# A change to a kernel

A Trainium2 kernel in raw Bass. Each change is traced through the code before it is run; then its result is given, and at the end why.

## The inputs

From the reference program:

~~~python
D_MODEL = 1024
BATCH = 1
SEQ = 1024
DEPTH = 1
CTX_LEN = 256
GRID_W = 64
EPS = 1e-6
N_MOD = 6
A_WIDTH = D_MODEL
A_GROUPS = 8
A_GROUP_DIM = A_WIDTH // A_GROUPS
A_CHUNK = 128
B_HEADS = 4
B_DK = D_MODEL // 2 // B_HEADS
B_DV = D_MODEL // B_HEADS
B_QK_WIDTH = B_HEADS * B_DK
B_V_WIDTH = B_HEADS * B_DV
GATE_RANK = 16
GATE_TEMP = 16.0
GLA_CHUNK = 64
D_FF = ((8 * D_MODEL // 3 + 255) // 256) * 256
IN_SIZES = (A_WIDTH, A_WIDTH, B_QK_WIDTH, B_QK_WIDTH, B_V_WIDTH, B_V_WIDTH,
            GATE_RANK, GATE_RANK, D_MODEL, D_MODEL)
_first_inputs = first_inputs
_narrow_inputs = first_inputs
LRU_WIDTH = D_MODEL
LRU_HEADS = 16
LRU_BLOCK = LRU_WIDTH // LRU_HEADS
CONV_WIDTH = 4
CONV_LEFT = 2
RGLRU_C = 8.0
N_DIR = 2
N_HEADS = 16
N_KV_HEADS = 4
HEAD_DIM = 64
GROUP = N_HEADS // N_KV_HEADS
WINDOW = 128
BLOCK = 128
D_FF_2 = ((8 * D_MODEL // 3 + 255) // 256) * 256
N_BRANCH = 2
Q_W = N_HEADS * HEAD_DIM
KV_W = N_KV_HEADS * HEAD_DIM
NEG_INF = -1e30
def setup_inputs(seed=0):
    out = dict(first_inputs(seed))
    for name, value in second_inputs(seed + 1).items():
        if name != "x":
            out[name + "_2"] = value
    return out
def setup_inputs(seed=0):
    import zlib
    import numpy as np
    out = dict(_drawn_inputs(seed))
    spreads = {}
    factors = {'b_alpha_f': 7.525,
     'b_alpha_b': 5.873,
     'b_gate_2': 33.739,
     'lru_ba_2': 61.502,
     'lru_bx_2': 42.102,
     'attn_sink_2': 8.0}
    for name, (base, spread) in spreads.items():
        noise = np.random.default_rng([zlib.crc32(name.encode()), seed]).standard_normal(out[name].shape)
        drawn = base * np.exp(spread * noise) if base else spread * noise
        out[name] = __import__('jax').numpy.asarray(drawn.astype(out[name].dtype))
    for name, factor in factors.items():
        out[name] = (out[name] * factor).astype(out[name].dtype)
    return out
~~~

## The kernel

This version passes the check below. Parts that the changes do not touch are left out, as marked.

~~~python
from contextlib import ExitStack
import numpy as np
import concourse.bass as bass
from concourse import mybir
F = mybir.dt.float32
R = mybir.dt.float32r
I32 = mybir.dt.int32
ALU = mybir.AluOpType
ACT = mybir.ActivationFunctionType
AX = mybir.AxisListType
T = 1024
TC = 256
# ... lines 13 to 16 left out
NT = 4
# ... lines 18 to 24 left out
    def up(self):
        self.n += 1
        self.ends[self.engine] = self.now()
        return self.sem, self.step
    def at(self, k):
        return self.sem, (self.base + k * self.step if k > 0 else 0)
    def now(self):
        return self.at(self.n)
class Plan:
    pass
# ... lines 35 to 37 left out
    def wait_ge(self, sem, value):
        if self.seen.get(id(sem), 0) < value:
            self.seen[id(sem)] = value
            self.engine.wait_ge(sem, value)
# ... lines 42 to 46 left out
        self.bank_free, self.mm, self.ev = [], None, None
        self.kind, self.dst, self.off, self.scale = "plain", None, 0, 1.0
        self.starts, self.turned_before, self.split_before = False, None, None
        self.slot, self.slot_free = 0, []
        self.vq, self.vq_free, self.tr, self.tc, self.turn_free = 0, [], None, None, []
def weight_order():
    order = [("al", 0)]
# ... lines 54 to 69 left out
    order = []
# ... lines 71 to 76 left out
def beside(n_fill, work, rate, due=0.0):
    order, at = [], 0
    for j in range(n_fill):
        order.append(("fill", j))
        due += rate
        while due >= 1:
            due -= 1
            if at < len(work):
                order.append(work[at])
                at += 1
    return order + work[at:]
def program(nc, D, out):
    pe, ac, dv, po, sp = nc.tensor, nc.scalar, nc.vector, nc.gpsimd, nc.sync
    PEW, ACW, DVW, POW, SPW = Waiter(pe), Waiter(ac), Waiter(dv), Waiter(po), Waiter(sp)
# ... lines 91 to 93 left out
    def sig(engine, name):
        if spare[engine]:
            return spare[engine].pop()
        step = 16 if engine in ("in", "out") else 1
        made["sems"] += 1
        return Sig(nc.alloc_semaphore(f"{engine}_{name}_{made['sems']}"), step, engine, ends)
    def retire(*sigs):
        for s in sigs:
            s.base, s.n, s.planned = s.base + s.n * s.step, 0, 0
            spare[s.engine].append(s)
    top = ExitStack()
    count = [0]
    def alloc(stack, shape, dt, name):
        count[0] += 1
        return stack.enter_context(nc.sbuf_tensor(f"s_{name}{count[0]}", shape, dt))
    def scratch(name, shape, dt=F):
        return nc.dram_tensor("d_" + name, shape, dt, kind="Internal").ap()
    XH = alloc(top, [128, 8, T], R, "xh")
    XL = alloc(top, [128, 8, T], R, "xl")
# ... lines 113 to 116 left out
    ACC = alloc(top, [128, T], F, "acc")
    RB = alloc(top, [128, T], F, "rb")
    ident = alloc(top, [128, 128], F, "ident")
    ones = alloc(top, [128, 128], F, "ones")
    MOD = alloc(top, [128, 48], F, "mod")
    MODC = alloc(top, [128, 16], F, "modc")
    VEC = alloc(top, [128, 240], F, "vec")
# ... lines 124 to 131 left out
    B = [top.enter_context(nc.psum_tensor(f"p_{i}", [128, 512], F)) for i in range(8)]
    V = {}
    at = 0
    for name, n in VECTORS:
        V[name] = at
        at += n
    def vec(name, m):
        return VEC[:, V[name] + m:V[name] + m + 1]
    w_in = [sig("in", f"weight_in{s}") for s in range(NS)]
    w_hi, w_lo = sig("ac", "weight_high"), sig("dv", "weight_low")
    mm = sig("pe", "product")
# ... lines 143 to 145 left out
    stored = [sig("out", f"stored{s}") for s in range(NT)]
    split_hi = sig("ac", "high_part")
    acown, dvown = sig("ac", "own"), sig("dv", "own")
# ... lines 149 to 153 left out
    slot_free = [[] for _ in range(NT)]
    ring = [0]
    written = {}
    XT = [None, None]
# ... lines 158 to 162 left out
        for _ in range(n):
# ... lines 164 to 166 left out
    order = weight_order()
# ... lines 168 to 199 left out
        p.mm = mm.at(more("mm"))
        return p
    def frees(p, engine):
        p.ev = (evA if engine == "A" else evD).at(more("ev" + engine))
        bank_free[p.bank] = [p.ev]
    def products_pe(jobs, mids=None):
        n, c = jobs[0].n, jobs[0].half * jobs[0].n
        H, L = jobs[0].x
        for k in range(8):
            if mids and k in mids:
                mids[k]()
            for t in jobs[0].ready[k]:
                PEW.wait_ge(*t)
            for p in jobs:
                w, o = p.i % NW, B[p.bank][:, 0:n]
                wh, wl = WH[:, w, k * 128:k * 128 + 128], WL[:, w, k * 128:k * 128 + 128]
                if k == 0:
                    for t in p.bank_free:
                        PEW.wait_ge(*t)
                    PEW.wait_ge(*w_hi.at(p.i + 1))
                    PEW.wait_ge(*w_lo.at(p.i + 1))
                pe.matmul(o, wh, H[:, k, c:c + n], start=(k == 0), stop=False)
                pe.matmul(o, wh, L[:, k, c:c + n], start=False, stop=False)
                last = pe.matmul(o, wl, H[:, k, c:c + n], start=False, stop=(k == 7))
                if k == 7:
                    last.then_inc(*mm.up())
# ... lines 226 to 235 left out
        slot_free[s] = [t]
        written.setdefault(key, []).append(t)
        written.setdefault(key[0], []).append(t)
    VF = [ACC[:, 0:512], ACC[:, 512:1024], RB[:, 0:512], RB[:, 512:1024]]
    def plan_fill(items, banks, turn_bank, parts, vf_free):
        jobs, turns, before, first_turn = [], 0, None, planned["tr"]
        def plan_turn(b):
            b.turn_free = bank_free[turn_bank]
            b.tr, b.tc = tr.at(more("tr")), tc.at(more("tc"))
            bank_free[turn_bank] = [b.tc]
            b.slot = take()
            b.slot_free = slot_free[b.slot]
            store_planned(b.slot, (b.key, b.m))
        for name, m, ctx, kind, dst, key, scale, off in items:
            ps = parts(ctx)
            for col, half, n, x, ready in ps:
                p = job(name, m, banks[len(jobs) % len(banks)], col, n, half, x, ready)
                frees(p, "D" if kind == "split" else "A")
                p.kind, p.dst, p.key, p.scale, p.off = kind, dst, key, scale, off
                p.starts = (col == ps[0][0])
                if before is not None and before.kind == "turned":
                    plan_turn(before)
                    p.turned_before = before
                p.split_before = before if before is not None and before.kind == "split" else None
                if kind == "split":
                    p.hi = split_hi.due()
                    p.slot, p.slot_free = take_slot()
                    store_planned(p.slot, (key, m))
                    p.slot2, p.slot2_free = take_slot()
                    store_planned(p.slot2, (key, m))
                elif kind == "turned":
                    p.vq = turns % 4
                    p.vq_free = vf_free if turns < 4 else [tr.at(first_turn + turns - 3)]
                    turns += 1
                else:
                    p.slot = take()
                    p.slot_free = slot_free[p.slot]
                    store_planned(p.slot, (key, m))
                jobs.append(p)
                before = p
            used[p.i] = p.mm
        return jobs
    def fill_pe(p, turn_bank):
        products_pe([p])
        b = p.turned_before
        if b:
            PEW.wait_ge(*b.ev)
# ... lines 283 to 285 left out
            for c in range(b.n // 128):
                last = pe.transpose(B[turn_bank][:, c * 128:c * 128 + 128], VF[b.vq][:, c * 128:c * 128 + 128], ident[:])
# ... lines 288 to 317 left out
        dv.scalar_tensor_tensor(out=TMP[:, p.slot2, 0:p.n].bitcast(R), in0=B[p.bank][:, 0:p.n], scalar=p.scale, in1=TMP[:, p.slot, 0:p.n],
                                op0=ALU.mult, op1=ALU.subtract).then_inc(*evD.up())
# ... lines 320 to 350 left out
    def ended(*outs):
        return [ends[e] for e in ("pe", "ac", "dv", "po") if e in ends] + [s.now() for s in outs]
    def stage0():
# ... lines 354 to 356 left out
        AD = alloc(p0, [128, 2, 2048], F, "ad")
# ... lines 358 to 362 left out
        ad_in = [sig("in", f"ad{k}") for k in range(2)]
        silu = sig("ac", "silu_c")
        ada = sig("pe", "ada")
        squares, added = sig("ac", "squares"), sig("dv", "squares_added")
# ... lines 367 to 380 left out
        which = {"c": 0, 0: 1, 1: 2}
# ... lines 382 to 518 left out
            dv.tensor_scalar(BG2[:, :], VEC[:, V["bg"] + 8:V["bg"] + 16], 0.5, None, ALU.mult).then_inc(*const.up())
# ... lines 520 to 574 left out
        DG = alloc(p1, [128, 2, 512], F, "dg")
        cmask = alloc(p1, [128, 512], F, "cmask")
        cb = alloc(p1, [128, 1024], F, "cb")
# ... lines 578 to 618 left out
        items = [("k", 3, True, "plain", dK, "k", 1.0, 0)]
        items += [("vv", m, True, "turned", dV, "v", 1.0, 0) for m in range(8)]
        items += [("q", m, False, "plain", dQ, "q", scale_q, TC) for m in range(4)]
        jobs = plan_fill(items, [0, 1, 2], 3, parts, [x_lo.at(24)])
        units = [(d, h, part) for d in range(2) for h in range(4) for part in range(3)]
        steps = beside(len(jobs), [("side", s) for s in range(33)], 1)
# ... lines 625 to 767 left out
        gone = ended(*d_out)
# ... lines 769 to 787 left out
        b_in, k_in, q_in, v_in, am_in = (sigs2("in", n) for n in ("gate", "key", "query", "value", "mask"))
# ... lines 789 to 797 left out
        parts = lambda ctx: [(TC, 0, 512, (XH, XL), XT[0]), (TC + 512, 1, 512, (XH, XL), XT[1])]
        old_banks = [list(t) for t in bank_free]
        items = [("v", m, False, "turned", dVm, "vm", 1.0, TC) for m in range(8)]
        items += [("u", m, False, "plain", dU, "u", 1.0, TC) for m in range(8)] + [("r", m, False, "plain", dR, "r", 1.0, TC) for m in range(8)]
        jobs = plan_fill(items, [0, 1], TB, parts, [tr.at(planned["tr"])])
# ... lines 803 to 811 left out
        work = a[:2]
        for x in range(2, len(a) + 2):
            work += ([a[x]] if x < len(a) else []) + ([b[x - 2]] if x - 2 < len(b) else [])
        steps = beside(len(jobs), [("scan", w) for w in work], 98 / 48)
# ... lines 816 to 822 left out
        last = {6: old_banks[6], 7: old_banks[7]}
# ... lines 824 to 1048 left out
        gone = ended()
# ... lines 1050 to 1070 left out
        biased, ready = sig("dv", "biased"), sig("dv", "mlp_out")
        squares, scaled = sig("ac", "head_squares"), sig("dv", "heads_scaled")
        parts = lambda ctx: [(TC, 0, 512, (XH, XL), XT[0]), (TC + 512, 1, 512, (XH, XL), XT[1])]
        mix_free = [bank_free[3], bank_free[4]]
        items = [("ga", m, False, "plain", dGA, "ga", 1.0, TC) for m in range(8)]
        items += [("gb", m, False, "plain", dGB, "gb", 1.0, TC) for m in range(8)]
        jobs = plan_fill(items, [0, 1], 2, parts, [])
        work = []
# ... lines 1079 to 1084 left out
        steps = beside(len(jobs), work, 57 / 30)
# ... lines 1086 to 1245 left out
        gone = ended(*mo_out)
# ... lines 1247 to 1252 left out
    sq, sumP, sumD = sig("ac", "square"), sig("po", "squares_summed"), sig("dv", "squares_summed")
# ... lines 1254 to 1260 left out
    def plan_square(m, h, src, total):
        s = Plan()
        s.m, s.h, s.src, s.sq = m, h, src, sq.due()
        s.slot = None
        s.sum = s.sq
        if m:
            s.slot, s.free = take_slot()
            s.sum = total.due()
            slot_free[s.slot] = [s.sum]
        return s
    def square_act(s, acc, free, scale=1.0):
        ACW.wait_ge(*s.src)
        c = slice(512 * s.h, 512 * s.h + 512)
        if s.slot is None:
            for t in free:
                ACW.wait_ge(*t)
            ac.activation(acc[:, c], RES[:, s.m, c], ACT.Square, scale=scale).then_inc(*sq.up())
        else:
            for t in s.free:
                ACW.wait_ge(*t)
            ac.activation(TMP[:, s.slot, :], RES[:, s.m, c], ACT.Square, scale=scale).then_inc(*sq.up())
    def square_pool(s, before):
        if s.slot is not None:
            a = ACC[:, 512 * s.h:512 * s.h + 512]
# ... lines 1285 to 1293 stand in the diff
    def columns_pe(acc, h, total, at):
        PEW.wait_ge(*total)
# ... lines 1296 to 1300 left out
    def diagonal_dve(o, r, ready):
        DVW.wait_ge(*ready)
        dv.tensor_tensor(o.rearrange("p (c t) -> p c t", c=4), ident[:, :].rearrange("p (o t) -> p o t", o=1).to_broadcast([128, 4, 128]),
                         r.rearrange("p (c o) -> p c o", o=1).to_broadcast([128, 4, 128]), ALU.mult).then_inc(*diag.up())
# ... lines 1305 to 1309 left out
    def sums_pe(c):
        columns_pe(ACC, c.h, c.total, 0)
        bank_free[6 + c.h] = [c.rooted]
# ... lines 1313 to 1356 left out
    def norm_dve(n, scale, shift, hook=None):
# ... lines 1358 to 1391 left out
        merged = sig("dv", "merged")
# ... lines 1393 to 1405 left out
        last = [wa[-2][2][1].mm, wa[-1][2][1].mm]
# ... lines 1407 to 1409 left out
        last = [wb[-2][2][1].mm, wb[-1][2][1].mm]
# ... lines 1411 to 1413 left out
        for pairs, key, src in ((wa, "ga", dGA), (wb, "gb", dGB)):
# ... lines 1415 to 1519 left out
        pairs = plan_pairs(name)
        arrived, squares, ready = [], {}, {}
# ... lines 1522 to 1532 left out
        s0 = plan_sums(0, squares[(7, 0)].sum)
# ... lines 1534 to 1612 left out
    def ffn(one, two, gate_first, gain, ready, late, acc_free, rb_scale, hooks):
        events, done, f_token, f_free = [], {}, {}, [None] * 4
        last_x = [None, None]
        sums, sums2 = {}, {}
# ... lines 1617 to 1683 left out
        def second_pe(e):
            for j in e.js:
                o = B[j.bank][:, :]
                for x, (i, t) in enumerate(zip(e.tiles, e.g)):
# ... lines 1688 to 1696 left out
                    last = pe.matmul(o, wl, xh, start=False, stop=(x == 1))
# ... lines 1698 to 1729 left out
        def dve_():
            hooks.start_dve()
            for e in events:
# ... lines 1733 to 1735 left out
                if e.kind == "first":
                    y, c = TMP[:, e.slot, :], slice(512 * e.h, 512 * e.h + 512)
                    DVW.wait_ge(*e.u.mm)
                    DVW.wait_ge(*e.g.ev)
                    dv.tensor_tensor(y, B[e.u.bank][:, :], y, ALU.mult).then_inc(*evD.up())
                    DVW.wait_ge(*e.hi)
                    dv.tensor_tensor(FL[:, e.s, c], y, FH[:, e.s, c].bitcast(F), ALU.subtract).then_inc(*f_lo.up())
                else:
                    for j in e.js:
                        y = RES[:, j.m, 512 * j.h:512 * j.h + 512]
                        DVW.wait_ge(*j.mm)
# ... lines 1747 to 1753 stand in the diff
        def pool_():
            for e in events:
                for j in (e.js if e.kind == "second" and e.last else []):
                    s = sums[(j.m, j.h)]
                    square_pool(s, sums[(j.m - 1, j.h)].sum if j.m else s.sq)
        hooks.sums, hooks.sums2 = sums, sums2
# ... lines 1760 to 1765 left out
        hooks.ended = ended()
# ... lines 1767 to 1825 left out
            dv.tensor_tensor(FN[:, :], VEC[:, V["fin1"]:V["fin1"] + 8], VEC[:, V["nm2"]:V["nm2"] + 8], ALU.mult).then_inc(*gains.up())
# ... lines 1827 to 1834 left out
                dv.scalar_tensor_tensor(out=x, in0=x, scalar=vec("fin1", i), in1=B[6 + h][:, :], op0=ALU.mult, op1=ALU.mult).then_inc(*scaled.up())
# ... lines 1836 to 1857 left out
        k.done = lambda: retire(gains, factors, scaled, *out2)
# ... lines 1859 to 1870 left out
            dv.scalar_tensor_tensor(out=x, in0=x, scalar=vec("nfin", i), in1=B[6 + h][:, :], op0=ALU.mult, op1=ALU.mult).then_inc(*scaled.up())
# ... lines 1872 to 1898 left out
    def stage5(k, gone):
# ... lines 1900 to 1911 left out
        parts = lambda which: halves if which == "both" else halves[:1]
        items = []
        for m in range(1, 8):
# ... lines 1915 to 1923 stand in the diff
        softplus, decay = sig("ac", "softplus"), sig("dv", "decay")
        padded, conv_read, conv = sig("dv", "padded"), sig("dv", "u_read"), sig("dv", "conv")
        b_hi, b_lo, u_hi, u_lo = sig("ac", "gate_weights_high"), sig("dv", "gate_weights_low"), sig("ac", "u_high"), sig("dv", "u_low")
        g_mm, gate = sig("pe", "gate_product"), sig("ac", "gate")
        z_gate, log_a, tanh, exp_a = sig("ac", "z_gate"), sig("dv", "log_decay"), sig("ac", "tanh"), sig("ac", "decay")
        gated, root, drive = sig("dv", "gated"), sig("ac", "beta_root"), sig("dv", "drive")
        gelu, scan, merged, m_out = sig("ac", "gelu"), sig("dv", "scan"), sig("dv", "merged"), sig("out", "merged")
        work = [[("load", 0)], [], [("conv_a", 0)], [("conv_b", 0)], []]
        for m in range(8):
            n = m + 1 if m < 7 else None
# ... lines 1934 to 1940 stand in the diff
        Ig = [RES[:, 4, :], RES[:, 5, :]]
# ... lines 1942 to 1955 stand in the diff
        def old_res(wait):
            for s in k.out2:
                wait(*s.at(2))
        def sp_():
# ... lines 1960 to 1962 left out
            SPW.wait_ge(*padded.at(1))
# ... lines 1964 to 2011 left out
        def lru_act(op):
# ... lines 2013 to 2021 left out
            elif op[0] == "gates":
# ... lines 2023 to 2026 left out
                for w in range(2):
                    for h in range(2):
                        n = 8 * m + 4 * d + 2 * w + h
                        ACW.wait_ge(*g_mm.at(n + 1))
                        ac.activation((Rg if w == 0 else Ig)[d][:, h * 512:h * 512 + 512], B[4 + n % 4][:, :], ACT.Sigmoid,
                                      bias=vec("lba" if w == 0 else "lbx", 8 * d + m)).then_inc(*gate.up())
# ... lines 2033 to 2088 left out
                dv.tensor_scalar(UC, UP[:, 0:T], vec("cw", 4 * m), None, ALU.mult).then_inc(*dvown.up())
                for c in (1, 2):
                    DVW.wait_ge(*dvown.now())
                    dv.scalar_tensor_tensor(out=UC, in0=UP[:, c:c + T], scalar=vec("cw", 4 * m + c), in1=UC, op0=ALU.mult, op1=ALU.add).then_inc(*dvown.up())
            elif op[0] == "conv_b":
                DVW.wait_ge(*dvown.now())
                dv.scalar_tensor_tensor(out=UC, in0=UP[:, 3:3 + T], scalar=vec("cw", 4 * m + 3), in1=UC, op0=ALU.mult, op1=ALU.add).then_inc(*conv_read.up())
                DVW.wait_ge(*conv_read.at(m + 1))
                dv.tensor_scalar(UC, UC, vec("cb", m), None, ALU.add).then_inc(*conv.up())
# ... lines 2098 to 2127 left out
        def dve_():
# ... lines 2129 to 2137 left out
            dv.tensor_tensor(s2, s2, s1, ALU.add).then_inc(*dvown.up())
            DVW.wait_ge(*dvown.now())
            dv.tensor_scalar(SPL[:, :], s2, -8.0, None, ALU.mult).then_inc(*decay.up())
            dv.memset(UP[:], 0.0).then_inc(*padded.up())
# ... lines 2142 to 2147 left out
        def pool_():
# ... lines 2149 to 2152 left out
            for what, w in steps:
                if what == "fill":
# ... lines 2155 to 2164 stand in the diff
        act_()
# ... lines 2166 to 2187 stand in the diff
        units = [(blk, pair, kv) for blk in range(8) for pair in range(2) for kv in range(2)]
        n_units = len(units)
# ... lines 2190 to 2199 stand in the diff
        ready = {"second": (TC + 512, 1, 512, (XH, XL), XT[1]), "new first": (TC, 0, 512, (XH, XL), new[0])}
        items = [("z1b", m, "second", "tanh", dZ1, "z1b", 1.0, TC) for m in range(8)]
# ... lines 2202 to 2208 stand in the diff
            steps += ([("unit", u)] if u >= 0 else []) + [("fill", j) for j in range(16) if places[j] == u]
        def span(u):
            blk = units[u][0]
            k0, k1 = max(0, blk - 1), min(8, blk + 2)
            return k0, (k1 - k0) * 128, (k0 - blk + 1) * 128
        def q_load(u):
            blk, pair, kv = units[u]
            for a in range(4):
                for t in written[("q2", 4 * pair + a)]:
                    POW.wait_ge(*t)
            POW.wait_ge(*sc_mm.at(4 * (u - 2)))
            for y, src in enumerate((dQh, dQl)):
                po.dma_start(QS[u % 3][64 * y:64 * y + 64, :, :],
                             src[4 * pair:4 * pair + 4, 64 * kv:64 * kv + 64, blk * 128:blk * 128 + 128].rearrange("a p t -> p a t")).then_inc(*q_in[u % 3].up())
        def gate_load(g):
            blk, pair = g // 2, g % 2
# ... lines 2225 to 2234 left out
        def sp_():
            for t in gone:
                SPW.wait_ge(*t)
            sp.dma_start(ADD[:], D["alibi"]).then_inc(*ad_in.up())
            for t in written["v2"]:
                SPW.wait_ge(*t)
            sp.dma_start(Vt[:, :, :], dV2.rearrange("c p f -> p c f")).then_inc(*v_in.up())
# ... lines 2242 to 2247 left out
        def scores_pe(u):
            blk, pair, kv = units[u]
            k0, n, a0 = span(u)
# ... lines 2251 to 2275 stand in the diff
            k0, n, a0 = span(2 * g)
            PEW.wait_ge(*copied.at(8 * g + 8))
            PEW.wait_ge(*v_in.at(1))
# ... lines 2279 to 2285 left out
            x.then_inc(*weighed.up())
# ... lines 2287 to 2297 left out
        def turn_act(u):
            k0, n, a0 = span(u)
            ACW.wait_ge(*weighed.at(u // 2))
            for a in range(4):
                ACW.wait_ge(*turned.at(4 * u + a + 1))
# ... lines 2303 to 2315 stand in the diff
            ACW.wait_ge(*merged.at(g + 1))
            ACW.wait_ge(*x_free[blk // 4])
            ac.activation(XH[:, 4 * pair:4 * pair + 4, blk * 128:blk * 128 + 128], ZB[g % 2], ACT.Copy).then_inc(*x_hi.up())
# ... lines 2319 to 2329 left out
                if u < n_units:
                    exps_act(u)
# ... lines 2332 to 2370 stand in the diff
            DVW.wait_ge(*zb_in[s].at(g // 2 + 1))
            dv.scalar_tensor_tensor(out=ZB[s], in0=ZB[s], scalar=1.0, in1=B[7][:, :].rearrange("p (a t) -> p a t", a=4), op0=ALU.add, op1=ALU.mult).then_inc(*gated.up())
            DVW.wait_ge(*gated.at(g + 1))
            DVW.wait_ge(*mb_in[s].at(g // 2 + 1))
            dv.tensor_tensor(ZB[s], ZB[s], MB[s], ALU.add).then_inc(*merged.up())
        def y_dve(g):
            blk, pair = g // 2, g % 2
            c = slice(blk * 128, blk * 128 + 128)
            DVW.wait_ge(*y_x[g][0])
            dv.tensor_tensor(XL[:, 4 * pair:4 * pair + 4, c], ZB[g % 2], XH[:, 4 * pair:4 * pair + 4, c].bitcast(F), ALU.subtract).then_inc(*x_lo.up())
# ... lines 2381 to 2412 stand in the diff
                elif u + 2 < n_units:
                    q_load(u + 2)
# ... lines 2415 to 2420 left out
        for b in (2, 3, 4):
            bank_free[b] = [biased.at(128)]
        bank_free[5] = bank_free[6] = [copied.at(128)]
# ... lines 2424 to 2430 stand in the diff
        gone = attended.gone
        pairs = []
# ... lines 2433 to 2443 left out
        ready, squares = {}, {}
# ... lines 2445 to 2453 left out
        for m in range(8):
            f = Plan()
# ... lines 2456 to 2462 stand in the diff
                j.q, j.lq_free, j.arrived = plan_gate(j.ev)
                ready[(j.m, 1)] = j.ev
                squares[(j.m, 1)] = plan_square(j.m, 1, j.ev, sumP)
        plan_after(pairs[0])
        s0 = plan_sums(0, squares[(7, 0)].sum)
# ... lines 2468 to 2477 left out
        def sp_():
# ... lines 2479 to 2486 left out
            for js in pairs:
                weights_sp(ahead(js[0].i, 2) + NS)
                for j in js:
# ... lines 2490 to 2496 stand in the diff
            for j in js:
                square_act(squares[(j.m, 1)], ACC, [])
# ... lines 2499 to 2512 left out
        def after_dve(js):
            for j in js:
                DVW.wait_ge(*j.mm)
                DVW.wait_ge(*j.arrived)
                dv.tensor_tensor(RES[:, j.m, 512:1024], B[j.bank][:, :], lq[:, j.q, :], ALU.add).then_inc(*evD.up())
        def dve_():
# ... lines 2519 to 2521 left out
            for f in first:
                DVW.wait_ge(*f.part)
# ... lines 2524 to 2529 stand in the diff
            after_dve(pairs[1])
            weights_dve(ahead(pairs[2][0].i, 2))
            norm_dve(n0, lambda i: vec("nf2", i), None, lambda: after_dve(pairs[2]))
            weights_dve(ahead(pairs[3][0].i, 2))
            after_dve(pairs[3])
# ... lines 2535 to 2544 stand in the diff
        dve_()
        pool_()
# ... lines 2547 to 2561 left out
    dU2, dG2, dZ0, dZ1, dM, dW2 = (scratch(n, [8, 128, T]) for n in ("u2", "g2", "z0", "z1", "mg", "wo2"))
    dQh, dQl, dKh, dKl = (scratch(n, [8 if n[0] == "q" else 2, 128, T], R) for n in ("q2h", "q2l", "k2h", "k2l"))
# ... lines 2564 to 2566 left out
    ctok, second, gone = stage0()
    gone = stage1(ctok, second, gone)
    pc.close()
    scanned, gone = stage2(gone)
    gone = stage3(scanned, gone)
# ... lines 2572 to 2577 left out
    ready, late = residual_stage("wo", lambda m: MOD[:, 16 + m:17 + m], D["xT"], None, lambda i: GS[:, 16 + i:17 + i], lambda i: MOD[:, 24 + i:25 + i], lq_free, ygone, [], [])
    k = between(ready)
# ... lines 2580 to 2588 stand in the diff
    ready, late = stage7(attended)
    k = at_the_end(ready)
    ffn("f12", "f22", True, lambda m: ones[:, 0:1], ready, late, late.acc_free, None, k)
    p4.close()
# ... lines 2593 to 2599 stand in the diff
           norm2_g, w_ffn_in, w_ffn_out, final_norm_g, norm_mix_g_2, w_in_2, b_gate_2, conv_w_2,
           conv_b_2, lru_lambda_2, lru_wa_2, lru_ba_2, lru_wx_2, lru_bx_2, attn_sink_2, w_out_2,
           norm_ffn_g_2, w_ffn_in_2, w_ffn_out_2, norm_final_g_2):
    def cols(v):
        return np.asarray(v).reshape(-1, 128).T
# ... lines 2605 to 2608 left out
    heads = np.array([h for a in range(2) for i in range(4) for h in (8 * a + i, 8 * a + 4 + i)])
    perm = (heads[:, None] * 64 + np.arange(64)).reshape(-1)
    D = {}
# ... lines 2612 to 2618 left out
    at = 0
# ... lines 2620 to 2649 left out
    bg = b_gate_2[0].reshape(2, 1024)[:, perm]
    parts = {
        "b_ada": cols(b_ada[0]), "n1": cols(norm1_g[0]), "n2": cols(norm2_g[0]),
        "b_al": np.concatenate([cols(b_alpha_f[0]), cols(b_alpha_b[0])], 1), "gn": cols(gla_norm_g[0]),
# ... lines 2654 to 2659 stand in the diff
    D["vec"] = np.ascontiguousarray(np.concatenate([v, np.zeros((128, 240 - v.shape[1]), f)], 1))
    D["ident"] = np.eye(128, dtype=f)
    cm = np.ones((128, 512), f)
    cm[:, ::64] = 0
    D["cmask"] = cm
    j, i = np.arange(128)[:, None], np.arange(128)[None]
    D["amask0"] = ((j // 64 == i // 64) & (j <= i)).astype(np.int32)
# ... lines 2667 to 2673 stand in the diff
    from concourse.bass_utils import run_bass_kernel_spmd
    D = layout(**{k: np.asarray(v) for k, v in inputs.items()})
# ... lines 2676 to 2682 left out
~~~

## The check

Each version is built for the chip and then run in the instruction-level simulator with its race detector on. The run must end, and the outputs must be finite and agree with the reference within bounds. A version can fail by a data race, a semaphore race, a deadlock, NaN or inf, wrong values, a read of memory that it has not written, or a refusal by the build. The simulator fills memory that was never written with NaN and refuses most reads of bytes that still belong to an earlier tile.

## Change 1, to the kernel above

~~~diff
--- before.py
+++ after.py
@@ -1285,9 +1285,9 @@
             POW.wait_ge(*s.sq)
             POW.wait_ge(*before)
             po.tensor_tensor(a, a, TMP[:, s.slot, :], ALU.add).then_inc(*sumP.up())
-    def square_dve(s, before):
+    def square_dve(s, before, acc):
         if s.slot is not None:
-            a = RB[:, 512 * s.h:512 * s.h + 512]
+            a = acc[:, 512 * s.h:512 * s.h + 512]
             DVW.wait_ge(*s.sq)
             DVW.wait_ge(*before)
             dv.tensor_tensor(a, a, TMP[:, s.slot, :], ALU.add).then_inc(*sumD.up())
@@ -1747,7 +1747,7 @@
                         DVW.wait_ge(*j.before)
                         dv.scalar_tensor_tensor(out=y, in0=B[j.bank][:, :], scalar=gain(j.m), in1=y, op0=ALU.mult, op1=ALU.add).then_inc(*evD.up())
                         if e.last and rb_scale:
-                            square_dve(sums2[(j.m, j.h)], sums2[(j.m - 1, j.h)].sum if j.m else sums2[(j.m, j.h)].sq)
+                            square_dve(sums2[(j.m, j.h)], sums2[(j.m - 1, j.h)].sum if j.m else sums2[(j.m, j.h)].sq, RB)
                         if e.last and j.h == 1 and j.m in hooks.dve:
                             hooks.dve[j.m]()
                 weights(weights_dve, e, True)
@@ -1915,9 +1915,9 @@
             items += [("u2", m, "both", "plain", dU2, "u2", 1.0, TC), ("g2", m, "both", "plain", dG2, "g2", 1.0, TC), ("z0", m, "both", "plain", dZ0, "z0", 1.0, TC)]
         items += [("k2", m, "both", "split", (dKh, dKl), "k2", 1.0, TC) for m in range(2)]
         items += [("v2", m, "both", "turned", dV2, "v2", 1.0, TC) for m in range(2)]
-        items += [("q2", m, "both", "split", (dQh, dQl), "q2", 0.125, TC) for m in range(8)]
+        items += [("q2", m, "both", "split", (dQh, dQl), "q2", vec("qs", m), TC) for m in range(8)]
         items += [("z1", m, "first", "tanh", dZ1, "z1", 1.0, TC) for m in range(8)]
-        jobs = plan_fill(items, [0, 1], 2, parts, [k.n[1].x[7][1]])
+        jobs = plan_fill(items, [0, 1, 3], 2, parts, [k.n[1].x[7][1]])
         k.last_first_half = jobs[-1].mm
         gate_free = {4: bank_free[4], 5: bank_free[5], 6: [k.c[0].input[7]], 7: [k.c[1].input[7]]}
         up_in, bd_in, gl_in, z0_in = (sig("in", n) for n in ("u", "gate_weights", "g", "z0"))
@@ -1934,7 +1934,7 @@
             work += [[("gates", m, 0)], [("gates", m, 1)]]
             for front, back in (("load", "decay"), (None, "gated"), ("conv_a", "drive"), ("conv_b", "scan"), (None, "merge")):
                 work.append(([(front, n)] if front and n else []) + [(back, m)])
-        steps = beside(len(jobs), [("lru", w) for w in work], len(work) / len(jobs))
+        steps = beside(len(jobs), [("lru", w) for w in work], len(work) / (len(jobs) - 3))
         p5 = ExitStack()
         UCs, HH, SQ = [RES[:, 0, :], RES[:, 1, :]], RES[:, 6, :], RES[:, 7, :]
         Rg = [RES[:, 2, :], RES[:, 3, :]]
@@ -1942,14 +1942,14 @@
         UP = alloc(p5, [128, T + 3], F, "up")
         UH = alloc(p5, [128, T], R, "uh")
         UL = alloc(p5, [128, T], R, "ul")
-        GL = alloc(p5, [128, T], F, "gl")
-        Z0 = alloc(p5, [128, T], F, "z0")
         BD = alloc(p5, [128, 512], F, "bd")
         BH = alloc(p5, [128, 512], R, "bh")
         BL = alloc(p5, [128, 512], R, "bl")
+        GL = alloc(p5, [128, T], F, "gl")
+        Z0 = alloc(p5, [128, T], F, "z0")
+        tm = alloc(p5, [128, 4, T], F, "tm")
         SPL = alloc(p5, [128, 16], F, "spl")
         s12 = alloc(p5, [128, 2, 16], F, "s12")
-        tm = alloc(p5, [128, 4, T], F, "tm")
         lam = VEC[:, V["lam"]:V["lam"] + 16]
         s1, s2 = s12[:, 0, :], s12[:, 1, :]
         bounds = (0, 512, 1024)
@@ -2155,10 +2155,17 @@
                     fill_pool(jobs[w])
                     continue
                 for op in w:
-                    if op[0] == "merge":
-                        POW.wait_ge(*merged.at(op[1] + 1))
-                        po.dma_start(dM[op[1]], HH).then_inc(*m_out.up())
-                        written.setdefault("mg", []).append(m_out.now())
+                    if op[0] == "merge" and op[1] < 7:
+                        store_merged(op[1])
+        def store_merged(m):
+            POW.wait_ge(*merged.at(m + 1))
+            po.dma_start(dM[m], HH).then_inc(*m_out.up())
+            written.setdefault("mg", []).append(m_out.now())
+        last = Plan()
+        last.store = lambda: store_merged(7)
+        last.merged, last.m_out, last.stored = merged, m_out, m_out.at(8)
+        last.tiles_free = [g_mm.at(64), conv_read.at(8), b_lo.at(8)]
+        last.products = k.last_first_half
         pool_()
         sp_()
         pe_()
@@ -2166,22 +2173,25 @@
         dve_()
         for b in range(4, 8):
             bank_free[b] = [gate.at(60 + b - 3)]
-        gone = ended(m_out)
+        last.gone = ended() + [last.stored]
         retire(up_in, bd_in, gl_in, z0_in, softplus, decay, padded, conv_read, conv, b_hi, b_lo, u_hi, u_lo, g_mm, gate, z_gate, log_a, tanh, exp_a,
-               gated, root, drive, gelu, scan, merged, m_out)
+               gated, root, drive, gelu, scan)
         k.done()
         p5.close()
-        return gone
-    def stage6(first_half_done, gone):
+        return last
+    def stage6(before):
+        gone = before.gone
         p6 = ExitStack()
         PT = [alloc(p6, [128, 4, 3, 128], F, "pt") for _ in range(2)]
         PR = [alloc(p6, [128, 4, 384], F, "pr") for _ in range(3)]
+        mn_, es_, dn_ = ([alloc(p6, [128, 4], F, n) for _ in range(2)] for n in ("mn", "es", "dn"))
+        NSINK = alloc(p6, [128, 16], F, "ns")
+        alloc(p6, [128, 472], F, "unused")
+        KK = [[alloc(p6, [128, T], R, n) for n in ("k1", "k2")] for _ in range(4)]
         Vt = alloc(p6, [128, 8, 256], F, "vt")
+        ADD = alloc(p6, [128, 384], F, "ad")
+        alloc(p6, [128, 256], F, "unused")
         QS = [alloc(p6, [128, 4, 128], R, "qs") for _ in range(3)]
-        DG = [alloc(p6, [128, 4, 128], F, "dg") for _ in range(2)]
-        ADD = alloc(p6, [128, 384], F, "ad")
-        mx_, es_, dn_ = ([alloc(p6, [128, 4], F, n) for _ in range(2)] for n in ("mx", "es", "dn"))
-        K1, K2 = (alloc(p6, [128, 4, T], R, n) for n in ("k1", "k2"))
         ZB = [ACC[:, 512 * s:512 * s + 512].rearrange("p (a t) -> p a t", a=4) for s in range(2)]
         MB = [RB[:, 512 * s:512 * s + 512].rearrange("p (a t) -> p a t", a=4) for s in range(2)]
         slopes = [float(2.0 ** (-8.0 * (h + 1) / 16)) for h in range(16)]
@@ -2190,10 +2200,10 @@
         key_in, q_in = [sig("out", f"keys{x}") for x in range(4)], [sig("out", f"queries{x}") for x in range(3)]
         zb_in, mb_in = [sig("in", f"z1_{s}") for s in range(2)], [sig("in", f"merged{s}") for s in range(2)]
         v_in, ad_in = sig("in", "values"), sig("in", "alibi")
-        padded = sig("dv", "keys_padded")
+        padded, negated = sig("dv", "keys_padded"), sig("dv", "sinks_negated")
         sc_mm, biased = sig("pe", "scores"), sig("dv", "biased")
-        sink_d, neg_max, exps = sig("dv", "sink_shifted"), sig("dv", "maximum"), sig("ac", "exponentials")
-        inverse, turned, copied, weighed = sig("dv", "inverse"), sig("pe", "weights_turned"), sig("ac", "weights_copied"), sig("pe", "weighed")
+        sink_d, exps = sig("dv", "sink_shifted"), sig("ac", "exponentials")
+        divided, turned, copied, weighed = sig("dv", "inverse"), sig("pe", "weights_turned"), sig("ac", "weights_copied"), sig("pe", "weighed")
         gated, merged = sig("dv", "gated"), sig("dv", "merged")
         y_x = [x_tokens(1)[0] for g in range(16)]
         new = [[y_x[8 * h + 6 + k // 4] for k in range(8)] for h in range(2)]
@@ -2202,7 +2212,7 @@
         items += [("wo2", m, "new first", "plain", dW2, "wo2", 1.0, TC) for m in range(8)]
         sc_free, turn_free, out_free = {b: bank_free[b] for b in (2, 3, 4)}, {b: bank_free[b] for b in (5, 6)}, bank_free[7]
         jobs = plan_fill(items, [0, 1], 2, lambda which: [ready[which]], [])
-        x_free = [first_half_done, jobs[7].mm]
+        x_free = [before.products, jobs[7].mm]
         places = [-1, -1, 0, 1, 2, 4, 7, 10] + [20, 22, 25, 28, 31, 32, 33, 34]
         steps = []
         for u in range(-1, n_units + 4):
@@ -2251,25 +2261,25 @@
             x = 2 * pair + kv
             PEW.wait_ge(*q_in[u % 3].at(2 * (u // 3) + 2))
             PEW.wait_ge(*key_in[x].at(3))
-            PEW.wait_ge(*padded.at(1))
+            PEW.wait_ge(*padded.at(x + 1))
             for a in range(4):
                 i = 4 * u + a
                 b = 2 + i % 3
                 for t in (sc_free[b] if i < 3 else [biased.at(i - 2)]):
                     PEW.wait_ge(*t)
                 q, c = QS[u % 3][:, a, :], slice(k0 * 128, k0 * 128 + n)
-                pe.matmul(B[b][:, 0:n], q, K1[:, x, c], start=True, stop=False)
-                pe.matmul(B[b][:, 0:n], q, K2[:, x, c], start=False, stop=True).then_inc(*sc_mm.up())
+                pe.matmul(B[b][:, 0:n], q, KK[x][0][:, c], start=True, stop=False)
+                pe.matmul(B[b][:, 0:n], q, KK[x][1][:, c], start=False, stop=True).then_inc(*sc_mm.up())
         def turn_pe(u):
             k0, n, a0 = span(u)
-            PEW.wait_ge(*inverse.at(u + 1))
             for a in range(4):
                 i = 4 * u + a
                 b = 5 + a % 2
+                PEW.wait_ge(*divided.at(i + 1))
                 for t in (turn_free[b] if i < 2 else [copied.at(i - 1)]):
                     PEW.wait_ge(*t)
                 for c in range(n // 128):
-                    x = pe.matmul(B[b][:, c * 128:c * 128 + 128], PR[u % 3][:, a, c * 128:c * 128 + 128], DG[u % 2][:, a, :], start=True, stop=True)
+                    x = pe.transpose(B[b][:, c * 128:c * 128 + 128], PR[u % 3][:, a, c * 128:c * 128 + 128], ident[:])
                 x.then_inc(*turned.up())
         def weigh_pe(g):
             blk, pair = g // 2, g % 2
@@ -2303,13 +2313,12 @@
                 ac.activation(PT[u % 2][:, a, 0:n // 128, :], B[5 + a % 2][:, 0:n].rearrange("p (c t) -> p c t", t=128), ACT.Copy).then_inc(*copied.up())
         def exps_act(u):
             k0, n, a0 = span(u)
-            P, mx, es, dn = PR[u % 3], mx_[u % 2], es_[u % 2], dn_[u % 2]
+            P, mn, es, dn = PR[u % 3], mn_[u % 2], es_[u % 2], dn_[u % 2]
             ACW.wait_ge(*sink_d.at(u + 1))
             ac.activation(es[:, :], es[:, :], ACT.Exp)
-            ACW.wait_ge(*neg_max.at(u + 1))
-            ACW.wait_ge(*inverse.at(u - 1))
+            ACW.wait_ge(*divided.at(4 * (u - 1)))
             for a in range(4):
-                x = ac.activation(P[:, a, 0:n], P[:, a, 0:n], ACT.Exp, bias=mx[:, a:a + 1], accum_out=dn[:, a:a + 1])
+                x = ac.activation(P[:, a, 0:n], P[:, a, 0:n], ACT.Exp, bias=mn[:, a:a + 1], scale=-1.0, accum_out=dn[:, a:a + 1])
             x.then_inc(*exps.up())
         def y_act(g):
             blk, pair = g // 2, g % 2
@@ -2332,39 +2341,30 @@
         def scores_dve(u):
             blk, pair, kv = units[u]
             k0, n, a0 = span(u)
+            mn, es = mn_[u % 2], es_[u % 2]
+            c = 8 * pair + 4 * kv
             DVW.wait_ge(*ad_in.at(1))
+            DVW.wait_ge(*negated.at(1))
             DVW.wait_ge(*turned.at(4 * (u - 2)))
+            DVW.wait_ge(*exps.at(u - 1))
             for a in range(4):
                 i = 4 * u + a
                 DVW.wait_ge(*sc_mm.at(i + 1))
-                dv.scalar_tensor_tensor(out=PR[u % 3][:, a, 0:n], in0=ADD[:, a0:a0 + n], scalar=-slopes[4 * (2 * pair + kv) + a], in1=B[2 + i % 3][:, 0:n],
-                                        op0=ALU.mult, op1=ALU.add).then_inc(*biased.up())
-        def exps_dve(u):
-            blk, pair, kv = units[u]
+                dv.tensor_tensor_reduce(out=PR[u % 3][:, a, 0:n], in0=B[2 + i % 3][:, 0:n], in1=ADD[:, a0:a0 + n], scale=-slopes[c + a],
+                                        scalar=NSINK[:, c + a:c + a + 1], op0=ALU.add, op1=ALU.min, accum_out=mn[:, a:a + 1]).then_inc(*biased.up())
+            DVW.wait_ge(*biased.at(4 * u + 4))
+            DVW.wait_ge(*divided.at(4 * (u - 1)))
+            dv.tensor_tensor(es[:, :], VEC[:, V["sink"] + c:V["sink"] + c + 4], mn[:, :], ALU.add).then_inc(*sink_d.up())
+        def divide_dve(u):
             k0, n, a0 = span(u)
-            P, mx, es = PR[u % 3], mx_[u % 2], es_[u % 2]
-            c = V["sink"] + 8 * pair + 4 * kv
-            sink = VEC[:, c:c + 4]
-            DVW.wait_ge(*biased.at(4 * u + 4))
-            DVW.wait_ge(*exps.at(u - 1))
-            dv.tensor_reduce(mx[:, :], P[:, :, 0:n], AX.X, ALU.max).then_inc(*dvown.up())
-            DVW.wait_ge(*dvown.now())
-            dv.tensor_tensor(mx[:, :], mx[:, :], sink, ALU.max).then_inc(*dvown.up())
-            DVW.wait_ge(*dvown.now())
-            DVW.wait_ge(*inverse.at(u - 1))
-            dv.tensor_tensor(es[:, :], sink, mx[:, :], ALU.subtract).then_inc(*sink_d.up())
-            DVW.wait_ge(*sink_d.at(u + 1))
-            dv.tensor_scalar(mx[:, :], mx[:, :], -1.0, None, ALU.mult).then_inc(*neg_max.up())
-        def inverse_dve(u):
-            es, dn = es_[u % 2], dn_[u % 2]
+            P, es, dn = PR[u % 3], es_[u % 2], dn_[u % 2]
             DVW.wait_ge(*exps.at(u + 1))
             dv.tensor_tensor(dn[:, :], dn[:, :], es[:, :], ALU.add).then_inc(*dvown.up())
             DVW.wait_ge(*dvown.now())
             dv.reciprocal(dn[:, :], dn[:, :]).then_inc(*dvown.up())
             DVW.wait_ge(*dvown.now())
-            DVW.wait_ge(*turned.at(4 * (u - 1)))
-            dv.scalar_tensor_tensor(out=DG[u % 2][:, :, :], in0=ident[:, :].rearrange("p (o t) -> p o t", o=1).to_broadcast([128, 4, 128]), scalar=0.5,
-                                    in1=dn[:, :].rearrange("p (c o) -> p c o", o=1).to_broadcast([128, 4, 128]), op0=ALU.mult, op1=ALU.mult).then_inc(*inverse.up())
+            for a in range(4):
+                dv.tensor_scalar(P[:, a, 0:n], P[:, a, 0:n], dn[:, a:a + 1], 0.5, ALU.mult, ALU.mult).then_inc(*divided.up())
         def gate_dve(g):
             s = g % 2
             DVW.wait_ge(*weighed.at(g + 1))
@@ -2381,32 +2381,39 @@
         def dve_():
             for t in gone:
                 DVW.wait_ge(*t)
-            dv.memset(K2[64:128, :, :].bitcast(F), 0.0).then_inc(*padded.up())
+            for x in range(4):
+                dv.memset(KK[x][1][64:128, :].bitcast(F), 0.0).then_inc(*padded.up())
+            dv.tensor_scalar(NSINK[:, :], VEC[:, V["sink"]:V["sink"] + 16], -1.0, None, ALU.mult).then_inc(*negated.up())
             for what, u in steps:
                 if what == "fill":
                     fill_dve(jobs[u], 2)
                     continue
                 if u < n_units:
                     scores_dve(u)
-                    exps_dve(u)
                 if 1 <= u <= n_units:
-                    inverse_dve(u - 1)
+                    divide_dve(u - 1)
                 if u >= 4 and u % 2 == 0 and u // 2 - 2 < 16:
                     gate_dve(u // 2 - 2)
                 if u >= 5 and u % 2 == 1:
                     y_dve((u - 5) // 2)
+        def key_load(x):
+            for t in written[("k2", x // 2)]:
+                POW.wait_ge(*t)
+            c = slice(64 * (x % 2), 64 * (x % 2) + 64)
+            for y in range(2):
+                po.dma_start(KK[x][0][64 * y:64 * y + 64, :], dKh[x // 2][c, :]).then_inc(*key_in[x].up())
+            po.dma_start(KK[x][1][0:64, :], dKl[x // 2][c, :]).then_inc(*key_in[x].up())
         def pool_():
+            for t in before.tiles_free:
+                POW.wait_ge(*t)
+            for x in range(2):
+                q_load(x)
+                key_load(x)
+            before.store()
             for t in gone:
                 POW.wait_ge(*t)
-            for x in range(4):
-                for t in written[("k2", x // 2)]:
-                    POW.wait_ge(*t)
-                c = slice(64 * (x % 2), 64 * (x % 2) + 64)
-                for y in range(2):
-                    po.dma_start(K1[64 * y:64 * y + 64, x, :], dKh[x // 2][c, :]).then_inc(*key_in[x].up())
-                po.dma_start(K2[0:64, x, :], dKl[x // 2][c, :]).then_inc(*key_in[x].up())
-                if x < 2:
-                    q_load(x)
+            for x in (2, 3):
+                key_load(x)
             for what, u in steps:
                 if what == "fill":
                     fill_pool(jobs[u])
@@ -2424,7 +2431,8 @@
         bank_free[7] = [gated.at(16)]
         done = Plan()
         done.gone, done.scores, done.y0 = ended(), sc_mm.at(128), jobs[-1].mm
-        retire(*key_in, *q_in, *zb_in, *mb_in, v_in, ad_in, padded, sc_mm, biased, sink_d, neg_max, exps, inverse, turned, copied, weighed, gated, merged)
+        retire(*key_in, *q_in, *zb_in, *mb_in, v_in, ad_in, padded, negated, sc_mm, biased, sink_d, exps, divided, turned, copied, weighed, gated, merged,
+               before.merged, before.m_out)
         p6.close()
         return done
     def stage7(attended):
@@ -2456,7 +2464,7 @@
             f.m, f.part, f.done = m, part_in[m % 4].due(), summed.due()
             f.q, f.free, f.arrived = plan_gate(f.done)
             ready[(m, 0)] = f.done
-            squares[(m, 0)] = plan_square(m, 0, f.done, sumP)
+            squares[(m, 0)] = plan_square(m, 0, f.done, sumD)
             first.append(f)
         def plan_after(js):
             for j in js:
@@ -2490,7 +2498,7 @@
                     residual_sp(j.q, j.lq_free, j.m, 1)
         def pe_():
             products_pe(pairs[0])
-            products_pe(pairs[1], {4: lambda: sums_pe(s0)})
+            products_pe(pairs[1], {6: lambda: sums_pe(s0)})
             products_pe(pairs[2], {4: lambda: spread_pe(0, DIA[:, 0, :], s0.diag, n0.q[7])})
             products_pe(pairs[3])
         def after_act(js):
@@ -2524,6 +2532,9 @@
                 DVW.wait_ge(*f.arrived)
                 y = RES[:, f.m, 0:512]
                 dv.tensor_tensor(y, y, lq[:, f.q, :], ALU.add).then_inc(*summed.up())
+                if f.m:
+                    square_dve(squares[(f.m - 1, 0)], squares[(max(f.m - 2, 0), 0)].sum, ACC)
+            square_dve(squares[(7, 0)], squares[(6, 0)].sum, ACC)
             after_dve(pairs[0])
             sums_dve(s0, DIA[:, 0, :], [])
             weights_dve(ahead(pairs[1][0].i, 2))
@@ -2535,10 +2546,9 @@
         def pool_():
             for t in gone:
                 POW.wait_ge(*t)
-            order = [(m, 0) for m in range(8)] + [(m, 1) for m in range(8)]
-            for m, h in order:
-                s = squares[(m, h)]
-                square_pool(s, squares[(m - 1, h)].sum if m else s.sq)
+            for m in range(8):
+                s = squares[(m, 1)]
+                square_pool(s, squares[(m - 1, 1)].sum if m else s.sq)
         sp_()
         pe_()
         act_()
@@ -2580,9 +2590,9 @@
     ffn("f1", "f2", False, lambda m: MOD[:, 40 + m:41 + m], ready, late, late.acc_free, lambda m: vec("fin1", m), k)
     gone = k.ended
     p4.close()
-    gone = stage5(k, gone)
+    recurrent = stage5(k, gone)
     res_memory.close()
-    attended = stage6(k.last_first_half, gone)
+    attended = stage6(recurrent)
     RES = alloc(res_memory, [128, 8, T], F, "res")
     p4 = ExitStack()
     lq, FH, FL, DIA = tail_memory(p4)
@@ -2593,7 +2603,7 @@
     res_memory.close()
     top.close()
 VECTORS = [("b_ada", 48), ("n1", 8), ("n2", 8), ("b_al", 8), ("gn", 8), ("nm2", 8), ("lam", 16), ("lba", 16), ("lbx", 16),
-           ("cw", 32), ("cb", 8), ("bg", 16), ("sink", 16), ("nf2", 8), ("nfin", 8), ("fin1", 8)]
+           ("cw", 32), ("cb", 8), ("bg", 16), ("sink", 16), ("nf2", 8), ("nfin", 8), ("fin1", 8), ("qs", 8)]
 assert sum(n for _, n in VECTORS) <= 240
 def layout(x, c, ctx, c_ctx, w_ada, b_ada, norm1_g, w_in, ln_v_g, ln_v_b, w_spatial, b_spatial,
            w_alpha_f, b_alpha_f, w_alpha_b, b_alpha_b, gla_norm_g, w_branch_a, w_branch_b, w_out,
@@ -2654,6 +2664,7 @@
         "nm2": None, "lam": cols(lru_lambda_2[0][:, perm]), "lba": cols(lru_ba_2[0][:, perm]), "lbx": cols(lru_bx_2[0][:, perm]),
         "cw": conv_w_2[0][:, perm].reshape(4, 8, 128).transpose(2, 1, 0).reshape(128, 32), "cb": cols(conv_b_2[0][perm]),
         "bg": cols(bg), "sink": np.broadcast_to(attn_sink_2[0], (128, 16)), "nf2": cols(norm_ffn_g_2[0]), "nfin": cols(norm_final_g_2), "fin1": cols(final_norm_g),
+        "qs": cols(np.repeat(0.125 * 2.0 ** (0.5 * (heads + 1)), 64).astype(f)),
     }
     parts["nm2"] = cols(norm_mix_g_2[0])
     v = np.concatenate([parts[n] for n, _ in VECTORS], 1)
@@ -2667,7 +2678,7 @@
     D["amask1"] = ((j // 64 == i // 64) & (j >= i)).astype(np.int32)
     s = np.arange(384)[None]
     dist = np.abs(j + 128 - s)
-    D["alibi"] = np.where(dist <= 128, dist, 1e34).astype(f)
+    D["alibi"] = np.where(dist <= 128, -dist, -1e34).astype(f)
     return D
 def kernel(**inputs):
     import concourse.bacc as bacc
~~~

### Trace

1. The diff, hunk by hunk.
- `square_dve` takes `acc`; the ffn call passes `RB`.
- Stage 5: q2 scale becomes `vec("qs", m)`; fill banks `[0, 1, 3]`; step rate uses `len(jobs) - 3`; p5 tiles are reordered.
- Stage 5 pool: the store of merge 7 moves to stage 6 as `last.store`; `last` carries tokens; `merged` and `m_out` are retired later.
- Stage 6 tiles: `DG` goes; `NSINK`, `KK` and two spacers come; order changes.
- Semaphores: `negated` and `divided` replace `neg_max` and `inverse`.
- PE: scores read `KK`; turning becomes a transpose. ACT: exponential with `scale=-1.0`. DVE: `tensor_tensor_reduce`, then `divide_dve` in place.
- Pool: early `q_load`/`key_load` 0 and 1 before `gone`.
- Stage 7: first-half squares move from Pool to DVE (`sumD`, `ACC`); `sums_pe` moves from k=4 to 6.
- Host: `qs` vector, negated `alibi`.

2. Arithmetic of the softmax. `qs` is 0.125·2^(0.5(h+1)), which is 0.125/slope, since `slopes[h]` is 2^(-0.5(h+1)). PSUM holds s/slope. Taking the instruction as (in0 op0 in1)·scale, then a reduction from `scalar`, PR = (s/slope − dist)·(−slope) = −(s − slope·dist). The min starting at −sink gives mn = −max. `ac.activation(... bias=mn, scale=-1.0)` gives exp(s − slope·dist − max). `es` = sink + mn = sink − max. Masked columns hold 1e34·slope, at least about 4e31, and the exponential is 0. The Trainium skill does not say how this builder call orders scale and reduction, so its semantics are an assumption, but every other operand is consistent with it.

3. Does the head order of `qs` match? `heads` puts head 8·pair+4·kv+a at tile 4·pair+a, half kv. `q_load` reads tiles 4·pair.. and rows 64·kv.., and the slope index is `c + a` with c = 8·pair+4·kv. They agree. `cols` of 1024 entries gives [128, 8], one column per tile m.

4. VEC width: 48 + five of 8 (88) + three of 16 (136) + 32 + 8 (176) + 16 + 16 (208) + 8·3 (232) + `qs` 8 = 240. The assertion is `<= 240`, and the zero padding has width 0. It fits exactly.

5. `p.scale` is now an access pattern. The printed DVE user is `scalar=p.scale`, with [128,1] in SBUF at partition 0, in0 in PSUM and in1 in SBUF: legal as a pointer scalar. The ACT user lies in left-out lines; ScalarE accepts a per-partition scale according to the Trainium skill's ScalarE page.

6. Bank 3 in stage 5. Gate products use `B[4 + n % 4]`, the turn bank is 2, fills had 0 and 1. Bank 3's earlier user is carried in `bank_free[3]`, and `frees` replaces it; stage 6 then takes `sc_free` from `bank_free[3]`. The hand-over is by token at both ends.

7. Rate. Jobs: 42 + 4 + 4 + 16 + 8 = 74; work: 5 + 56 = 61; rate 61/71. `load` for n=1 is item 7, placed after about 10 fills, and its u2 jobs are the first two. For n=7 it falls near fill 58, past 42. Producers stay in front.

8. Can early loads hit live bytes? Offsets from RES start: RES ends at 32768. p5: UP to 36876, UH 40972, UL 45068, BD 47116, BH 49164, BL 51212, GL 55308, Z0 59404, tm 75788, SPL 75852, s12 75980. p6: PT 12288, PR to 30720, six small tiles 96, NSINK 64, spacer 1888: 32768 exactly. KK[0] and KK[1] take 32768..49152, that is UP, UH, UL, BD and most of BH. Vt starts at 65536, ADD 73728, spacer 75264, QS at 76288, past s12. If tiny tiles are padded to 32 bytes, KK starts 96 later and KK[1] ends at 49248, inside BL; QS at 76384 against a p5 end near 76000. Either rounding is safe.

9. Are those bytes free? UP: last read is conv_b's with `conv_read.up()`, awaited at 8. UH, UL, BH, BL: read by the gate products, 64 of them (n = 8m+4d+2w+h). BD: read for the split, `b_lo.at(8)`, and the products come after the split anyway. HH is RES row 6, outside KK and QS; PR covers it, and its writers wait on `gone`, which holds `m_out.at(8)`.

10. Does that create a cycle? Pool waits `tiles_free`, stored q2/k2, then `merged` 8 in `store_merged(7)`; all come from stage 5 instructions already queued. Others wait `m_out` 128 relative. Pool itself then waits `gone`, after having issued the store. No cycle. Tokens are fixed values taken before `retire`; later reuse only raises the semaphores. `m_out` and `merged` are not retired until stage 6 ends, when `m_out.n` is 8, so their bases come out right.

11. `written["mg"]` receives the last token only in stage 6. Any SP reader has waited on `gone`, hence on `last.stored`; Pool likewise. That covers the last token.

12. Keys: `padded` goes up four times; PE for x waits `x + 1`. Memset covers partitions 64..127 and the load 0..63 of `KK[x][1]`. `key_in[x].at(3)` counts two plus one loads. Good.

13. Score slots. u=0: all counts ≤0, no wait. u=2: `exps.at(1)` frees mn[0], `divided.at(4)` frees es[0] and, in ACT, dn[0]. u=3: `turned.at(4)` says unit 0's PR[0] has been turned. u=31: `turned.at(116)`, units 0..28, and PR[31%3] last held unit 28. DVE waits `biased.at(4u+4)` before `sink_d`, so ACT's single wait on `sink_d` covers PR and mn too. `exps` is on the last of ACT's activations, covering es as well.

14. `divide_dve`: add, wait, reciprocal, wait, then four scalings with separate increments. PE's `divided.at(i + 1)` matches a. The transpose with `ident` gives PR.T in fp32, the same shape as before; 0.5 moved into the scaling. DVE at step u runs scores(u), which needs divide(u−2), issued in step u−1. No circular wait.

15. New reduce: in0 PSUM, in1 SBUF, one PSUM input only; `NSINK` written under `negated`, awaited. out is SBUF. Legal per the printed operand rules; whether this builder takes a pointer `scalar` there is not shown.

16. Stage 7 sums. f.m=1 reaches squares[(0,0)] with slot None, a no-op. f.m=2 adds (1,0) after sq of m=0, which wrote ACC. f.m=7 adds (6,0); the trailing call adds (7,0). `sumD` is raised in the order of its `due` calls, 1..7. ACT's square (5,0) needs (1,0)'s sum, issued at f.m=2, so four slots do not lock. Pool touches only the second half of ACC.

17. `sums_pe` at k=6: DVE's `sums_dve` precedes `weights_dve(ahead(pairs[1]..))`. Could PE need those weights before k=6? `products_pe` waits weights only at k == 0, so the old k=4 had the same need; ready[4], ready[5] are stage 6 x tokens. Nothing new. ACT's order there is left out.

18. Weighing. No printed line gives a fault. The riskiest new access is the early key load into UP..BH, closed by `last.tiles_free`; next is the reduce call's meaning, which fits the algebra. The forecast is a pass, with residual doubt about the left-out ACT lines and the new instruction.

Verdict before the run: it passes the check (chance of passing: 77 in 100).

### Result

The version failed with a data race.

~~~text
RaceCondition: Single-core race (core 0)
WRITE(s_tmp6) without proper synchronization with prior op READ(s_tmp6) which is DVE instruction #1456, but this WRITE is only synchronized with DVE instructions through #1454.
Prior Instruction I-19656 : DVE TensorScalarPtr wait:S[out_stored3_15]>=688 out=[dt.float32r@s_tmp6_set+1536:[[2048, 128], [1, 512]]] in=[dt.float32@p_0_set:[[512, 128], [1, 512]], 1, dt.float32@s_tmp6_set+1024:[[2048, 128], [1, 512]]] op0=AluOpType.mult reverse0=False op1=AluOpType.subtract reverse1=False apply_transpose=False is_tensor_scalar_addr=False is_scalar_tensor_tensor=True is_tensor_tensor_scan=False negate_second_output=False  update:S[dv_bank_taken_7]++1
Current Instruction I-19054 : ACT Activation wait:S[out_stored2_14]>=704 out=[dt.float32r@s_tmp6_set+1024:[[2048, 128], [1, 512]]] in=[dt.float32@p_3_set:[[512, 128], [1, 512]], 0, 1, 0] func=ActivationFunctionType.Copy  update:S[ac_high_part_16]++1
~~~

## Trying a fix

ACT's Copy from `p_3` writes the high part into `s_tmp6+1024`, slot 2, while DVE #1456, the subtract of a split job in bank `p_0`, may still read it as `in1`; that job writes its low part to `+1536`, slot 3. ACT waits `out_stored2_14` >= 704, the store of slot 2, and is ordered with DVE only through #1454. A split job takes two of four slots, so a slot pair returns two jobs later. `store_planned` leaves only the store's token in `slot_free`. With `[0, 1]` that job also reused the bank, so PE waited for the earlier `evD`, and ACT, behind `mm`, inherited it. `[0, 1, 3]` moves bank reuse to the third job and drops that cover. The reader's token must join the slot's list; restoring two banks would undo the change.

~~~diff
--- before.py
+++ after.py
@@ -264,4 +264,5 @@
                     p.slot2, p.slot2_free = take_slot()
                     store_planned(p.slot2, (key, m))
+                    slot_free[p.slot] = slot_free[p.slot] + [p.ev]
                 elif kind == "turned":
                     p.vq = turns % 4
~~~

`p.ev` is the count raised by the very subtract that reads the slot, so any later owner, split, turned, tanh or square, waits for it besides the store. The low slot needs nothing: its store follows that subtract. With two banks the same event already preceded the second next job, so a cycle is unlikely. Doubt remains about whether every left-out consumer waits for the whole list, and about the new reduce and the stage 6 loads, which this failure may have hidden. Chance of passing: 80 in 100.

The patched version passed the check.

The pass confirms the missing order: the slot's next user now waits for DVE's subtract as well as the store. The patch cures the fault and keeps three banks; it gives up only an overlap that was unsafe. That the low part's store follows the subtract, and that each later owner waits for the whole list, rests on left-out lines. No hunk was tested alone, and the patched version was not run on a chip.

## Why change 1 failed

A slot may be rewritten once all its readers are done. For a split job the store of `p.slot` and DVE's read of it (`in1=TMP[:, p.slot, 0:p.n]`) are both readers, and the store can end before the other. Before the change, the wait for the old bank's token covered that second read. On a chip a late DVE could subtract overwritten data and give a wrong low part (not run); the Trainium skill's architecture overview calls unsynchronised concurrent access a real hazard.

The trace in hindsight. Step 6 stopped short. It took `[0, 1, 3]` as a question of who holds bank 3 and closed with "The hand-over is by token at both ends". That holds for the bank, but the step did not ask what else the bank's token protected.

The printed code shows the gap: `NT = 4`, two slots per split job, `slot_free[s] = [t]`, and banks picked by `len(jobs) % len(banks)`. Over successive split jobs, slots come round with period two and banks with period three. Step 7 even counted the 42 jobs before k2, without putting banks and slots beside them.

Step 5 quoted DVE's instruction only for operand legality. Step 18's "No printed line gives a fault" is therefore false. The doubt in steps 2 and 15 about the new reduce is not borne out: the patched version leaves that call alone and passes.

To carry over. When a change alters the number of PSUM banks in a rotation, list every reader of the SBUF slots that the same jobs rotate through, and check whether one of them was ordered only because the bank and the slot came round together. A slot token that names just the store does not cover another engine's read of that slot, unless the store, or the wait for its token, is itself ordered after that read.
